# A transformer block with two attention branches, gated projections and an FFN

A Trainium2 kernel in Tile, and a series of changes to it. Each change is traced through the code, then its result is given.

The kernel projects x to q, k, v and gates, runs softmax and stick-breaking attention over eight head pairs, applies gated projections, adds the residual, normalises, and runs a feed-forward network. Operands are split into high and low parts by `split`, and each product on the Tensor engine is the sum of three or four part products in PSUM banks. Large products use seven-product block schemes, whose sums and differences run largely on Vector and whose copies run largely on Scalar. In the printed lines, the SBUF tiles of 1024 columns come from tagged slots (`gt`, `op`, `xt`, `bw` and others) that a later tile takes once every access to the earlier one is done; q, k, v and intermediate results pass through DRAM tiles. The framework derives the semaphores from the tracked reads and writes, and `tc.keep_in_program_order` holds chosen instructions at their place in the code.

## The inputs

The reference program's inputs, by name, type and shape:

~~~text
x: float32 [1, 1024, 1024]
w_in: float32 [1, 1024, 5120]
b_gate: float32 [1, 2048]
rel_bias: float32 [1, 8, 513]
w_proj_a: float32 [1, 512, 1024]
w_proj_b: float32 [1, 512, 1024]
w_out: float32 [1, 1024, 1024]
ln1_g: float32 [1, 1024]
ln1_b: float32 [1, 1024]
w_ffn_in: float32 [1, 1024, 5632]
w_ffn_out: float32 [1, 2816, 1024]
ln2_g: float32 [1, 1024]
ln2_b: float32 [1, 1024]
~~~

## The kernel

This version passes the check below. Parts that the changes do not touch are left out, as marked.

~~~python
from contextlib import ExitStack
import numpy as np
import concourse.bacc as _bacc
import concourse.bass as bass
import concourse.tile as tile
from concourse import bass_utils, mybir
from concourse.masks import make_identity
from concourse._compat import with_exitstack
F32 = mybir.dt.float32
F32R = mybir.dt.float32r
AF = mybir.ActivationFunctionType
ALU = mybir.AluOpType
PSUM = bass.MemoryType.PSUM
DRAM = bass.MemoryType.DRAM
P = 128
S = 1024
D = 1024
KT = D // P
DH = 64
N_PAIR = 4
N_REL = 513
D_FF = 2816
NF = D_FF // P
ALPHA = 2.0 ** 0.25
EPS = 1e-5
BIG = 1e30
HW = 512
LO, HI = slice(0, HW), slice(HW, 2 * HW)
LAG = 2
LEAD = ((6, 8, 9, 9, 10, 10, 11, 11, 12, 12, 13, 13), (7, 8, 9, 9, 10, 10, 11, 11, 12, 12, 13, 14))
FILL = (18, 18, 18, 18, 18, 18, 18, 34, 40, 40, 39, 39, 40, 38, 38, 38)
AHEAD = 8
SLOTS = dict(bw=9, pt=4, yt=3, qs=2, kh=2, kl=2, v=2, gt=3, kp=4, op=8, xt=16)
BANKS = dict(mm=2, sc=2, tr=3, pv=1)
@with_exitstack
def hybrid_trunk_kernel(ctx: ExitStack, tc, x, xt, w_first, w_v, w_in, b_gate, rel_bias, w_proj,
                        w_out, ln1_g, ln1_b, w_ffn_in, w_ffn_out, ln2_g, ln2_b, out):
    nc = tc.nc
    cst = ctx.enter_context(tc.tile_pool(name="cst", bufs=1))
    sml = ctx.enter_context(tc.tile_pool(name="sml", bufs=4))
    ps = ctx.enter_context(tc.tile_pool(name="ps", bufs=1, space=PSUM))
    dr = ctx.enter_context(tc.tile_pool(name="dr", bufs=1, space=DRAM))
    pool = ctx.enter_context(tc.tile_pool(name="slots", bufs=1))
    def slot(tag, name, dtype=F32):
        return pool.tile([P, 1024], dtype, tag=tag, name=name, bufs=SLOTS[tag])
    turn_of = {}
    def cycle(tags, name, dtype=F32):
        turn_of[tags] = turn_of.get(tags, -1) + 1
        return slot(tags[turn_of[tags] % len(tags)], name, dtype)
    QKV = ("qs", "kh", "kl", "v")
    def bank(tag, name):
        return ps.tile([P, HW], F32, tag=tag, name=name, bufs=BANKS[tag])
    def dram(name, n):
        return [dr.tile([P, 1024], F32, name=f"{name}{i}") for i in range(n)]
# ... lines 55 to 57 left out
    ident = cst.tile([P, P], F32, name="ident")
    make_identity(nc, ident)
    neghalf = cst.tile([P, 1], F32, name="neghalf")
    nc.gpsimd.memset(neghalf, -0.5)
    bg = cst.tile([P, 16], F32, name="bg")
    q_dr = [dr.tile([2 * P, S], F32, name=f"q_dr{i}") for i in range(8)]
    k_dr = [dr.tile([2 * P, S], F32, name=f"k_dr{i}") for i in range(8)]
    v_dr = [dr.tile([P, 8192], F32, name=f"v_dr{i}") for i in range(2)]
# ... lines 66 to 70 left out
    SEVEN = [(f0, f0 + 2) for f0 in (2, 6, 10, 14)]
    ORDER = (1, 2, 6, 5, 7, 3, 4)
    s_dr = [[dram(f"s_dr{g}_{hf}_", 7) for hf in range(2)] for g in range(4)]
    rel_dr = dr.tile([8, 896], F32, name="rel_dr")
    def split(dst_h, dst_l, src):
        return (nc.scalar.copy(dst_h, src),
                nc.vector.tensor_tensor(dst_l, src, dst_h.bitcast(F32), ALU.subtract))
    def mm3(acc, pairs):
        n = len(pairs)
        i = 0
        for lh, ll, rh, rl in pairs:
            mm(acc, lh, rh, start=(i == 0), stop=False)
            mm(acc, lh, rl, start=False, stop=False)
            i += 1
            mm(acc, ll, rh, start=False, stop=(i == n))
    def prep_left(W, nm, src, tag="op", raw="gt"):
        L = W["L"] = slot(raw, f"wL{nm}")
        dma(L, src)
        W["hl"] = split_w(L, f"wl{nm}", tag)
    def split_w(raw, nm, tag):
        h = slot(tag, f"{nm}h", F32R)
        l = slot(tag, f"{nm}l", F32R)
        split(h, l, raw)
        return h, l
    def prep_right(W, nm, src, tag, tag_a=None):
        W["R"] = slot("gt", f"wR{nm}")
        dma(W["R"], src)
        right_sums_b(W, nm, tag)
        right_sums_a(W, nm, tag_a or tag)
    def right_sums_b(W, nm, tag):
        sub = ALU.subtract
        L, R = W["L"], W["R"]
# ... lines 103 to 109 left out
    def right_sums_a(W, nm, tag):
        R, ta = W["R"], W["ta"]
        nc.vector.tensor_tensor(ta[:, HI], R[:, HI], R[:, LO], ALU.subtract)
        W["ha"] = split_w(ta, f"wa{nm}", tag)
    def prep_last(W, nm, tag):
        c = slot(tag, f"wc{nm}", F32R)
        split(c[:, LO], c[:, HI], W["R"][:, HI])
        W["c"] = c
    def product(acc, W, ops, p, first):
        if p == 3:
            wh, wl = W["c"][:, LO], W["c"][:, HI]
# ... lines 121 to 130 left out
    added = []
    def pair_steps(nm, W, ops, c, done, xtag="mm"):
        st = {}
        def begin(key, tag, p):
            st[key] = bank(tag, f"{key}{nm}")
            product(st[key], W, ops, p, True)
        def add(dst, src):
            added[:] = [nc.vector.tensor_tensor(dst, src, dst, ALU.add)]
        def p1():
            begin("sx", xtag, 1)
            nc.scalar.copy(c("11"), st["sx"])
        def p2():
            begin("sy", "sc", 2)
            add(c("11"), st["sy"])
            done("11", None)
        def p6():
            product(st["sx"], W, ops, 6, False)
            nc.scalar.copy(c("12"), st["sx"])
        def p5():
            begin("sz", "sc", 5)
            nc.scalar.copy(c("22"), st["sz"])
        def p7():
            product(st["sx"], W, ops, 7, False)
            add(c("22"), st["sx"])
            done("22", None)
        def p3():
            product(st["sz"], W, ops, 3, False)
            add(c("12"), st["sz"])
            done("12", None)
        def p4():
            product(st["sx"], W, ops, 4, False)
            done("21", st["sx"])
# ... lines 163 to 167 left out
    V_AT = 5
    work.insert(V_AT, ("v",))
    N_GATE, N_SQUASHED = 5, 4
    work += [("g", j, 24 + j, 32 + j) for j in range(N_GATE)]
    Wa = [dict() for _ in work]
    def left(i):
        prep_left(Wa[i], f"p{i}", w_in[work[i][2]])
    def right(i):
        prep_right(Wa[i], f"p{i}", w_in[work[i][3]], "op")
        prep_last(Wa[i], f"p{i}", "kp")
# ... lines 178 to 186 left out
    def x_part(k, cs):
        return xraw[k][:, cs]
    warm = cst.tile([P, 256], F32, name="warm")
# ... lines 190 to 199 left out
    def x_in(ks, cs):
        for k in ks:
            dma(xraw[k][:, cs], xt[int(cs == HI), k])
    def split_x(k, cs):
        return split(xh[k][:, cs], xl[k][:, cs], x_part(k, cs))
    def in_order(instructions):
        for ins in instructions:
            tc.keep_in_program_order(ins)
# ... lines 208 to 211 left out
    for j in range(4):
        cs = (LO, HI)[j % 2]
        in_order(split(*(t[:, cs] for t in w0hl[j // 2]), w0raw[j // 2][:, cs]))
        for k in (2 * j, 2 * j + 1):
            in_order(split_x(k, LO))
# ... lines 217 to 219 left out
    def s_sums(kt):
        a_lo, a_hi, b_lo, b_hi = (x_part(k, cs) for k in (kt, kt + 4) for cs in (LO, HI))
        s24 = slot("kp", f"s24_{kt}")
        put = nc.vector.tensor_tensor
        put(b_hi, a_hi, b_hi, ALU.add)
        put(s24[:, LO], b_hi, a_lo, ALU.subtract)
        put(s24[:, HI], b_lo, s24[:, LO], ALU.subtract)
        put(b_lo, a_lo, a_hi, ALU.subtract)
        split(*sops["s24", kt], s24)
    def s13_split(kt, cs, src):
        split(*(t[:, cs] for t in sops["s13", kt]), x_part(kt + 4, src))
    def s_op(nm, half):
        return [tuple(t[:, half] for t in sops[nm, kt]) for kt in range(4)]
    ops_x = {1: [(xh[k][:, LO], xl[k][:, LO]) for k in range(4)],
             2: [(xh[k][:, LO], xl[k][:, LO]) for k in range(4, 8)],
             4: [(xh[k][:, HI], xl[k][:, HI]) for k in range(4, 8)],
             5: s_op("s13", LO), 7: s_op("s13", HI), 6: s_op("s24", LO), 3: s_op("s24", HI)}
    def small_inputs():
        rel_sb = cycle(QKV, "rel_sb")[0:8, 0:896]
        rel_in = cycle(QKV, "rel_in")[0:8, 0:N_REL]
        dma(rel_in, rel_bias)
        nc.vector.tensor_copy(rel_sb[:, 383:896], rel_in[:, ::-1])
        nc.vector.tensor_copy(rel_sb[:, 0:383], rel_in[:, 512:513].to_broadcast([8, 383]))
        dma(rel_dr, rel_sb)
        dma(bg, b_gate)
    def store_hl(d, hi, lo):
        parts = d.rearrange("(h n p) c -> n h p c", h=2, n=2)
        for n, t in enumerate((hi.bitcast(F32), lo)):
            dma(parts[n], t)
    def project_plain(i):
        pair = work[i][1]
        accs = {(side, half.start): bank("pv" if side and half == HI else "tr",
                                         f"plain{side}_{half.start}")
                for half in (LO, HI) for side in range(2)}
        def part(side, half, k, first, last):
            o = (k // 2 % 2) * HW + side * 2 * P + (k % 2) * P
            wh, wl = (t[:, o:o + P] for t in w0hl[k // 4])
            for n, (lw, rx) in enumerate(((wh, xh), (wh, xl), (wl, xh))):
                mm(accs[side, half.start], lw, rx[k][:, half], start=(first and n == 0),
                   stop=(last and n == 2))
        for k in range(KT):
            for side in range(2):
                part(side, LO, k, k == 0, k == KT - 1)
        for side in range(2):
            for k in order_k:
                part(side, HI, k, k == 0, k == KT - 1)
        def take():
            for side, (scale, d) in enumerate(((-0.125, q_dr), (1.0, k_dr))):
                h = cycle(("qs", "kl"), f"hi{side}_{i}", F32R)
                t = cycle(("qs", "kl"), f"lo{side}_{i}")
                for half in (LO, HI):
                    acc = accs[side, half.start]
                    nc.scalar.activation(h[:, half], acc, AF.Copy, scale=scale)
                    nc.vector.scalar_tensor_tensor(t[:, half], acc, scale,
                                                   h[:, half].bitcast(F32),
                                                   ALU.mult, ALU.subtract)
                store_hl(d[pair], h, t)
        return take
    def project(i):
        kind, pair = work[i][:2]
        tl = {}
        def tile_of(side):
            if side not in tl:
                tl[side] = cycle(("qs", "kl") if i < 3 and side == "1" else QKV, f"c{side}_{i}")
            return tl[side]
        def c(name):
            return tile_of(name[1])[:, (LO, HI)[int(name[0]) - 1]]
        def out_qk(side):
            scale = (-0.125 if pair < 4 else 0.125) if side == "1" else 1.0
            t = tl[side]
            h = cycle(QKV, f"hi{side}_{i}", F32R)
            nc.scalar.activation(h, t, AF.Copy, scale=scale)
            nc.vector.scalar_tensor_tensor(t, t, scale, h.bitcast(F32), ALU.mult, ALU.subtract)
            d = (q_dr, k_dr)[side == "2"]
            store_hl(d[pair], h, t)
        def out_g(side):
            col = (int(side) - 1) * 8 + pair
            if pair < N_SQUASHED:
                nc.scalar.activation(tl[side], tl[side], AF.Sigmoid, bias=bg[:, col:col + 1])
            dma(g_dr[2 * pair + int(side) - 1], tl[side])
        out = dict(qk=out_qk, g=out_g)[kind]
        def done(name, acc):
            if name == "21":
                nc.scalar.copy(c("21"), acc)
                out("1")
            elif name == "12":
                out("2")
# ... lines 307 to 320 left out
    def v_prepare(p):
        put, sub = nc.vector.tensor_tensor, ALU.subtract
        v_ops[p] = []
        for h in range(2):
            X, U, Z, Y = (v_src[n][h] for n in range(4))
# ... lines 326 to 338 left out
    def v_steps():
        bx, by, tiles = [None] * 4, [None] * 4, {}
        def spread(ap):
            return ap.rearrange("p (n c) -> p n c", n=8)
        def tile_of(name, j):
            if (name, j) not in tiles:
                tiles[name, j] = cycle(QKV, f"vc{name}_{j}")
            o = spread(tiles[name, j])
            return o[:, :, 0:DH].bitcast(F32R), o[:, :, DH:P]
        def done(name, j, src):
            hi, lo = tile_of(name, j)
            split(hi, lo, src)
            br, t = int(name in ("12", "22")), j + 4 * int(name[0] == "2")
            dma(v_dr[br][:, t * 1024:(t + 1) * 1024], tiles[name, j])
# ... lines 353 to 386 left out
    def aside_work(i):
        if i == 2:
            small_inputs()
        if i in (2, 6):
            sum_wo(i // 6)
        if i >= len(work) - 9:
            store_proj(i - len(work) + 9)
    def run_pairs(steps, left, right, also=lambda i: None, first=2, aside=lambda i: None,
                  then=lambda: None, wide=None, then_right=None):
        n = len(steps)
# ... lines 397 to 400 left out
        for i in range(n):
# ... lines 402 to 418 left out
            also(i)
    def begin_w(srcs, name, raw, hl, lo_eng, in_turn=False):
        r = raw(f"wr_{name}")
        srcs = srcs if isinstance(srcs, list) else [(slice(0, 1024), srcs)]
        for cs, src in srcs:
            ins = dma(r[:, cs], src)
            if in_turn:
                tc.keep_in_program_order(ins)
        def end(tied=False):
            hi = hl(f"wh_{name}", F32R)
            lo = hl(f"wl_{name}", F32R)
            for ins in (nc.scalar.copy(hi, r),
                        lo_eng.tensor_tensor(lo, r, hi.bitcast(F32), ALU.subtract)):
                if tied:
                    tc.keep_in_program_order(ins)
            return hi, lo
        return end
    def load_w(*args):
        return begin_w(*args)()
# ... lines 438 to 451 left out
    def store_proj(i):
        br, cc = divmod(i, 4)
        take = lambda name, dtype=F32: cycle(QKV, name, dtype)
        srcs = [(cs, w_proj[2 * cc + j][:, br * HW:(br + 1) * HW])
                for j, cs in enumerate((LO, HI))]
        for d, t in zip(wp_dr[i], load_w(srcs, f"proj{i}", take, take, nc.vector)):
            dma(d, t.bitcast(F32))
    def of(tag):
        return lambda name, dtype=F32: slot(tag, name, dtype)
    def begin_gate(i, lo_eng):
        return begin_w(w_in[24 + (i % 2) * 8 + i // 2], f"g{i}", of("op"), of("op"), lo_eng)
    def gate(i, w, half_way, freed=None):
        gt = slot("gt", f"gate{i}")
        acc = [bank("mm", f"gps{i}_{hf}") for hf in range(1 if freed is None else 2)]
        def part(hf, k):
            ks = slice(k * P, (k + 1) * P)
            for j, (lw, rx) in enumerate(((w[0], xh), (w[0], xl), (w[1], xh))):
                mm(acc[hf], lw[:, ks], rx[k][:, (LO, HI)[hf]], start=(k == j == 0),
                   stop=(k == KT - 1 and j == 2))
                yield 1.0
        def take(hf):
            nc.scalar.copy(gt[:, (LO, HI)[hf]], acc[hf])
# ... lines 474 to 481 left out
        else:
# ... lines 483 to 487 left out
            for hf in range(2):
# ... lines 489 to 493 left out
                freed(6 + 2 * hf)
        dma(g_dr[i], gt)
    def left_again(i):
        Wa[i]["L"] = slot("gt", f"wLp{i}")
        dma(Wa[i]["L"], w_in[work[i][2]])
    take = project_plain(0)
    s_sums(0)
    s_sums(1)
    left(2)
    Wa[1]["R"] = slot("gt", "wRp1")
    dma(Wa[1]["R"], w_in[work[1][3]])
    take()
# ... lines 506 to 509 left out
    def rest_of_start():
        right_sums_a(Wa[1], "p1", "op")
        for kt in range(4):
            s13_split(kt, LO, HI)
        for kt in range(4):
            s13_split(kt, HI, LO)
        prep_last(Wa[1], "p1", "kp")
    def right_or_v(i):
        if i + 1 == V_AT:
            v_load()
            v_prepare(1)
        else:
            right(i + 1)
    run_pairs([v_steps() if i == V_AT else project(i) for i in range(1, len(work))],
              lambda i: left(i + 1) if i > 2 else left_again(3) if i == 2 else None,
              right_or_v, first=3, then=rest_of_start, also=aside_work, wide=V_AT - 1, then_right=2)
    first_gate = 2 * N_GATE
    first_w = begin_gate(first_gate, nc.vector)()
    def load_qk(hd):
        i, h = hd["i"], hd["h"]
        n = 2 * i + h
        q, k = (d[i][h * P:(h + 1) * P] for d in (q_dr, k_dr))
        for key, part in (("qs", None), ("kh", 0), ("kl", DH)):
            t = hd[key] = slot(key, f"{key}{n}", F32R)
            if part is None:
                dma(t.bitcast(F32), q)
            else:
                for half in (slice(0, DH), slice(DH, P)):
                    dma(t[half].bitcast(F32), k[part:part + DH])
        if hd["br"] == 0:
            hd["end_bias"] = rel_bias_tile(hd)
    def load_v(hd):
        n = 2 * hd["i"] + hd["h"]
        t = slot("v", f"v{n}", F32R)
        hd["v"] = t.rearrange("p (t c) -> p t c", t=8)
        src = v_dr[n // 8].rearrange("p (t n c) -> p n t c", t=8, n=8)
        dma(hd["v"].bitcast(F32), src[:, n % 8])
    def scores(name, hd, b, c0, n):
        q = hd["qs"][:, b * P:(b + 1) * P]
        ksl = slice(b * P + c0, b * P + c0 + n)
        sc = bank("sc", name)
        mm(sc[:, 0:n], q, hd["kh"][:, ksl], start=True, stop=False)
        mm(sc[:, 0:n], q, hd["kl"][:, ksl], start=False, stop=True)
        return sc
    def weight_tiles(nm, g):
        if g == 0:
            return [slot("bw", f"w_{nm}_{i}") for i in range(4)]
        t = [slot("bw", f"w_{nm}_{i}") for i in range(2)]
        return [t[0][:, 0:512], t[0][:, 512:896], t[1][:, 0:256], t[1][:, 256:384]]
    def rel_bias_tile(hd):
        head = hd["n"]
        braw = slot("kp", f"braw{head}")
        src = rel_dr[head:head + 1, 0:640]
        dma(braw[:, 0:640],
            bass.AP(tensor=src.tensor, offset=src.offset, ap=[[1, P], [1, 640]]))
        def end(tied=True):
            bias = hd["bias"] = slot("kp", f"bias{head}")
            ins = nc.scalar.activation(bias[:, 0:640], braw[:, 0:640][:, ::-1], AF.Copy, scale=-1.0)
            if tied:
                tc.keep_in_program_order(ins)
            eng = nc.vector if tied else nc.gpsimd
            eng.memset(bias[0:DH, 576:640], BIG)
            eng.memset(bias[DH:P, 0:DH], BIG)
        return end
    undivided = []
    def flush_soft():
        while undivided:
            undivided.pop()()
    def soft_block(hd, b, s):
# ... lines 579 to 581 left out
        st = sml.tile([P, 4], F32, name=f"st_{nm}", tag="st", bufs=8)
# ... lines 583 to 593 left out
        def divide():
            nc.vector.reciprocal(st[:, 3:4], st[:, 2:3])
            nc.gpsimd.tensor_scalar(s[:, 0:w], s[:, 0:w], st[:, 3:4], 0.0, ALU.mult, ALU.add)
        undivided.append(divide)
    aside = []
    def ident_ps():
        if not aside:
            aside.append(bank("tr", "ident_ps"))
            nc.vector.memset(aside[0], 0.0)
            nc.vector.tensor_copy(aside[0][:, 0:P], ident)
        return aside[0]
# ... lines 605 to 626 left out
    def value_steps(hd, g, wt):
# ... lines 628 to 634 left out
        for i, kb in enumerate(kbs):
# ... lines 636 to 639 left out
            def turn(kb=kb, lo_q=lo_q, hi_q=hi_q, n=n, pts=pts):
                tp = bank("tr", f"tp_{nm}_{kb}")
                for qb in range(lo_q, hi_q + 1):
                    tr(tp[:, (qb - lo_q) * P:(qb - lo_q + 1) * P],
                       wt[qb - q0][:, (kb - qb) * P:(kb - qb + 1) * P], ident)
                pt = slot("pt", f"pt_{nm}_{kb}", F32R)
                split(pt[:, 0:n], pt[:, HW:HW + n], tp[:, 0:n])
                pts.append(pt)
            def mult(i=i, kb=kb, lo_q=lo_q, n=n, pts=pts):
                v = hd["v"]
                if i == 0:
# ... lines 651 to 656 left out
                if last:
# ... lines 658 to 667 left out
                    else:
# ... lines 669 to 673 left out
                        dma(other[r, gs], both[(DH, 0)[h]:(P, DH)[h], gs])
                        def add():
                            nc.gpsimd.tensor_tensor(yt[r, gs], yt[r, gs], yv[r, gs], ALU.add)
                            if h == 1 and g == 1:
# ... lines 678 to 685 left out
    def fill_all():
# ... lines 687 to 695 left out
        def freed(k):
            if k < 4:
                ends[k] = begin_y(k)
            if 1 < k < 6:
                ends[k - 2](LO)
                pieces.append(lambda: ends[k - 2](HI))
            elif k > 5:
                pieces.pop(0)()
# ... lines 704 to 706 left out
        for cc in range(4):
# ... lines 708 to 736 left out
            if cc < 3:
                w = got.pop()
    def begin_proj(br, cc):
        hl = [slot("op", f"wy{p}{br}_{cc}", F32R) for p in "hl"]
        for d, t in zip(wp_dr[4 * br + cc], hl):
            dma(t.bitcast(F32), d)
        return lambda: hl
    def begin_gA(c):
        t = slot("gt", f"gA{c}")
        dma(t, g_dr[2 * c])
        return t
    KEEP, kept = 5, {}
    yh, yl = [None] * 8, [None] * 8
    def begin_y(i):
        raw = slot("op", f"yraw{i}")
        dma(raw, y_dr[i])
        return lambda cs: split_y(i, raw, cs)
    def split_y(i, raw, cs):
        if yh[i] is None:
            yh[i] = slot("xt", f"yh{i}", F32R)
            yl[i] = slot("xt", f"yl{i}", F32R)
        hi, lo = yh[i][:, cs], yl[i][:, cs]
        tc.keep_in_program_order(nc.scalar.copy(hi, raw[:, cs]))
        tc.keep_in_program_order(
            nc.gpsimd.tensor_tensor(lo, raw[:, cs], hi.bitcast(F32), ALU.subtract))
    def squash(t, c, br):
        col = br * 8 + c
        if c >= N_SQUASHED:
            tc.keep_in_program_order(
                nc.scalar.activation(t, t, AF.Sigmoid, bias=bg[:, col:col + 1]))
    fill = fill_all()
    state = dict(t=0.0, done=False)
    def fill_until(t):
        while state["t"] < t and not state["done"]:
            try:
                state["t"] += next(fill)
            except StopIteration:
                state["done"] = True
    heads = []
    for i in range(8):
        ytile = []
        def yt_of(i=i, ytile=ytile):
            if not ytile:
                ytile.append(slot("yt", f"yt{i}"))
            return ytile[0]
        for h in range(2):
            heads.append(dict(br=i // 4, h=h, n=(i % 4) * 2 + h, yt=yt_of, i=i))
    wunits, vsteps = [], []
    for hd in heads:
        for g in range(2):
            box = []
            for j in range(4):
                def unit(hd=hd, g=g, j=j, box=box):
                    if j == 0:
                        box.extend(weight_tiles(f"{'ab'[hd['br']]}{hd['n']}_{g}", g))
                    (soft_block, stick_block)[hd["br"]](hd, 4 * g + j, box[j])
                wunits.append(unit)
            for st in range(8 - 4 * g):
                vsteps.append((hd, g, st, box))
    wo = {}
    def begin_wo(name, raws, tag):
        ends = [begin_w((wt_dr if name in wt_dr else wo_src)[name][j], f"o{name}_{j}", of(raw),
                        of(tag), nc.vector, True) for j, raw in enumerate(raws)]
        def end():
            wo[name] = [end_j() for end_j in ends]
        return end
    def wo_op(name, kt):
        cs = (LO, HI)[kt % 2]
        return tuple(t[:, cs] for t in wo[name][kt // 2])
    wi = 0
    pend = []
    steps_of = {}
    nhead = 12
    goal = 0.0
    for hd in heads[:2]:
        load_qk(hd)
    heads[0]["end_bias"](False)
    load_v(heads[0])
    for si, (hd, g, st, box) in enumerate(vsteps):
        hidx, pos = si // nhead, si % nhead
        if hidx < 14 and pos == 8:
            load_qk(heads[hidx + 2])
            if hidx < 6:
                later.append([3, heads[hidx + 2]["end_bias"]])
        if pos == 4:
            if hidx < 15:
                load_v(heads[hidx + 1])
            else:
                next_w = begin_proj(1, 3)()
                end_11, end_21 = (begin_wo(name, raws, "xt")
                                  for name, raws in (("11", ("qs", "kh")), ("21", ("kl", "v"))))
        if hidx == 15 and pos == 10:
            end_11()
        early = hd["br"] == 0 and st == LAG - 1 and len(pend) == LAG
        if early and g == 1:
            pend.pop(0)()
        while wi < min(hidx * 8 + LEAD[hd["br"]][pos], len(wunits)):
# ... lines 834 to 853 left out
        pend.append(mult)
        wait = hd["br"] == 0 and st == LAG
        while len(pend) > LAG + wait:
            pend.pop(0)()
# ... lines 858 to 864 left out
    m_ab = [[None] * 4 for _ in range(2)]
    acc_t = []
    def quarter(q):
        return slice(q * 2 * P, (q + 1) * 2 * P)
    def m_sums(kt, a, b):
        put, sub = nc.vector.tensor_tensor, ALU.subtract
        g, (q0, q1, q2, q3) = m_first[kt], (quarter(q) for q in range(4))
        split(g[:, q2], g[:, q3], b[:, q0])
        nc.scalar.copy(raw_22[:, quarter(kt)], b[:, q1])
        put(b[:, q1], a[:, q1], b[:, q1], ALU.add)
        put(a[:, q1], a[:, q0], a[:, q1], sub)
        put(a[:, q0], b[:, q1], a[:, q0], sub)
        put(b[:, q0], b[:, q0], a[:, q0], sub)
        for n, t in enumerate((a, b)):
            o = m_ab[n][kt] = slot("bw", f"m{'ab'[n]}_{kt}", F32R)
            split(o[:, LO], o[:, HI], t[:, LO])
    def more_acc(tag):
        tt = len(acc_t)
        acc_t.append(slot(tag, f"acc{tt}"))
        dma(acc_t[tt], x[tt * P:(tt + 1) * P, :])
    def m_op(p, kt):
        if p in (1, 2):
            q = 0 if p == 1 else 2
            return m_first[kt][:, quarter(q)], m_first[kt][:, quarter(q + 1)]
        if p == 4:
            return tuple(t[:, quarter(kt)] for t in ops_22)
        o, q = {6: (m_ab[0], 0), 7: (m_ab[0], 1), 3: (m_ab[1], 0), 5: (m_ab[1], 1)}[p]
        return o[kt][:, quarter(q)], o[kt][:, quarter(q + 2)]
    m_raw = {}
    def high(c):
        t = m_high[c] = cycle(QKV, f"mo{c}", F32R)
        split(t[:, LO], t[:, HI], m_raw[c][:, HI])
    for n, c in enumerate((6, 7, 5, 4, 2, 3, 1, 0)):
        if n % 2 == 0:
            w = next_w
            if n < 6:
                next_w = begin_proj(1, (2, 1, 0)[n // 2])()
        gB = slot("kp", f"gB{c}")
        dma(gB, g_dr[2 * c + 1])
        squash(gB, c, 1)
        if c in kept:
            mA = kept[c]
        else:
            mA = slot("op", f"mA{c}")
            dma(mA, m_dr[c])
        for hf, cs in enumerate((LO, HI)):
            acc = bank(("sc", "mm")[hf], f"yBps{c}_{hf}")
            mm3(acc, [(w[0][:, ks], w[1][:, ks], yh[4 + k][:, cs], yl[4 + k][:, cs])
                      for k, ks in ((k, slice((c % 2) * HW + k * P, (c % 2) * HW + (k + 1) * P))
                                    for k in range(4))])
            nc.vector.tensor_tensor(gB[:, cs], acc, gB[:, cs], ALU.mult)
            nc.vector.tensor_tensor(mA[:, cs], gB[:, cs], mA[:, cs], ALU.add)
        m_raw[c] = mA
        if c < 4:
            m_sums(c, m_raw[c + 4], mA)
            if n > 4:
                high(last_c)
            last_c = c
        else:
            g = m_first[c - 4]
            split(g[:, quarter(0)], g[:, quarter(1)], mA[:, quarter(0)])
            high(c)
        if n == 0:
            end_21()
        elif n == 3:
            more_acc("pt")
            more_acc("pt")
        elif n == 6:
            end_t2 = begin_wo("t2", ("gt", "gt"), "op")
    end_t2()
    end_t1 = begin_wo("t1", ("gt", "bw"), "op")
    end_22 = begin_wo("22", ("gt", "gt"), "xt")
    def bcast(src, t):
        dma(t, bass.AP(tensor=src.tensor, offset=src.offset, ap=[[0, P], [1, D]]))
        return t
    def layer_norm(t, g, b, name, quick, done=lambda cs: None, n_st=2):
        st = sml.tile([P, 24], F32, name=f"bn_{name}", tag="bn")
        mv = sml.tile([P, 3], F32, name=f"mv_{name}", tag="mv")
        w = D // n_st
        for j in range(n_st):
            nc.vector.bn_stats(st[:, 6 * j:6 * j + 6], t[:, j * w:(j + 1) * w])
        nc.vector.bn_aggr(mv[:, 0:2], st[:, 0:6 * n_st])
        nc.vector.tensor_scalar(mv[:, 2:3], mv[:, 1:2], EPS, None, ALU.add)
        nc.gpsimd.tensor_tensor(mv[:, 2:3], mv[:, 2:3], neghalf, ALU.pow)
        nc.vector.scalar_tensor_tensor(t, t, mv[:, 0:1], g, ALU.subtract, ALU.mult)
        if quick:
            for cs in (LO, HI):
                nc.vector.scalar_tensor_tensor(t[:, cs], t[:, cs], mv[:, 2:3], b[:, cs],
                                               ALU.mult, ALU.add)
                done(cs)
        else:
            nc.scalar.activation(t, t, AF.Copy, scale=mv[:, 2:3])
            nc.gpsimd.tensor_tensor(t, t, b, ALU.add)
            done(slice(0, D))
    ops_1 = {p: [] for p in range(1, 8)}
    x1raw, x1low, ops_21 = [], [], []
    def x1_operands(hf, acc_t):
        for kt in range(4):
            tps = []
            for k in (kt, kt + 4):
                tp = bank("tr", f"x1ps{hf}_{k}")
                for j in range(4):
                    ins = tr(tp[:, j * P:(j + 1) * P],
                             acc_t[4 * hf + j][:, k * P:(k + 1) * P], ident)
                    if j == k == 0:
                        tc.keep_in_program_order(ins)
                tps.append(tp)
            if hf == 0:
                raw = slot("op", f"x1raw{kt}")
                for i in range(2):
                    o = slot("xt", f"x1A1{i}_{kt}", F32R)
                    split(o[:, LO], o[:, HI], tps[i])
                    nc.scalar.copy(raw[:, (LO, HI)[i]], tps[i])
                    ops_1[1 + i].append((o[:, LO], o[:, HI]))
                x1raw.append(raw)
            else:
                low = slot("kp", f"x1low{kt}")
                for i, (o, to) in enumerate(((cycle(QKV, f"x1A21_{kt}", F32R), ops_21),
                                             (slot("pt", f"x1A22_{kt}", F32R), ops_1[4]))):
                    split(o[:, LO], o[:, HI], tps[i])
                    nc.scalar.copy(low[:, (LO, HI)[i]], tps[i])
                    to.append((o[:, LO], o[:, HI]))
                x1low.append(low)
        if hf == 0:
            return
        put, sub = nc.vector.tensor_tensor, ALU.subtract
        def split_two(src, pa, pb, tags, kt):
            h = cycle(tags, f"x1S{pa}{pb}h_{kt}", F32R)
            l = cycle(tags, f"x1S{pa}{pb}l_{kt}", F32R)
            split(h, l, src)
            ops_1[pa].append((h[:, LO], l[:, LO]))
            ops_1[pb].append((h[:, HI], l[:, HI]))
        for kt in range(4):
            raw, low = x1raw[kt], x1low[kt]
            put(low[:, HI], low[:, LO], low[:, HI], ALU.add)
            put(low[:, LO], raw[:, LO], low[:, LO], sub)
            put(raw[:, LO], low[:, HI], raw[:, LO], sub)
            put(raw[:, HI], raw[:, HI], raw[:, LO], sub)
            split_two(raw, 6, 3, ("xt",), kt)
        for kt in range(4):
            split_two(x1low[kt], 7, 5, QKV, kt)
    g1 = bcast(ln1_g, slot("kp", "ln1g"))
    b1 = bcast(ln1_b, slot("kp", "ln1b"))
    Wf = [dict() for _ in range(NF)]
    def left_f(f):
        prep_left(Wf[f], f"f{f}", w_ffn_in[f], "bw" if f == 2 else "op")
    def right_f(f):
        prep_right(Wf[f], f"f{f}", w_ffn_in[NF + f], "bw")
        if f > 1:
            prep_last(Wf[f], f"f{f}", "op")
    def plain_half(half, x1, between=lambda: None):
        accs = []
        for key, tag in (("hl", "mm"), ("hr", "sc")):
# ... lines 1018 to 1026 left out
    def plain_rest():
        plain_half(HI, ops_21 + ops_1[4])
        dma(h_dr[0], first_h[1])
    def up_steps(f):
        tl = {}
        def c(name):
            if name == "12":
                if "h" not in tl:
                    tl["h"] = cycle(("yt", "yt", "yt", "bw"), f"h{f}")
                return tl["h"][:, LO]
            if "t" not in tl:
                tl["t"] = slot(("yt", "yt", "bw")[f] if f < 3 else "kp", f"gt{f}")
            return tl["t"][:, LO if name == "11" else HI]
        def done(name, acc):
            if name == "11":
                nc.scalar.activation(c("11"), c("11"), AF.Silu)
            elif name == "12":
                nc.vector.tensor_tensor(c("12"), c("12"), c("11"), ALU.mult)
            elif name == "21":
                h = tl["h"]
                nc.scalar.activation(h[:, HI], acc, AF.Silu)
                nc.vector.tensor_tensor(h[:, HI], h[:, HI], c("22"), ALU.mult)
                if f in pair_of:
                    h_tiles[f] = h
                    if f % 2:
                        pieces.extend(left_sums(f - 1))
                else:
                    dma(h_dr[f], h)
        return pair_steps(f"f{f}", Wf[f], ops_1, c, done, "pv" if f == 2 else "mm")
    pair_of = {f + d: (g, i) for g, fs in enumerate(SEVEN) for i, f in enumerate(fs)
               for d in range(2)}
    h_tiles, pieces = {}, []
    def left_sums(f):
        g, i = pair_of[f]
        a, b = h_tiles.pop(f), h_tiles.pop(f + 1)
        def out(p, src):
            def piece():
                o = slot("op", f"sl{f}_{p}", F32R)
                o4 = o.rearrange("p (t k c) -> p t k c", t=2, k=2)
                split(o4[:, :, 0, :], o4[:, :, 1, :], src.rearrange("p (t c) -> p t c", t=2))
                for hf, cs in enumerate((LO, HI)):
                    dma(s_dr[g][hf][ORDER.index(p)][:, i * HW:(i + 1) * HW],
                        o[:, cs].bitcast(F32))
            return piece
        def put(dst, in0, in1, op):
            return lambda: nc.vector.tensor_tensor(dst, in0, in1, op)
        a_lo, a_hi, b_lo, b_hi = a[:, LO], a[:, HI], b[:, LO], b[:, HI]
        return [out(1, a_lo), out(4, b_hi),
                put(b_hi, a_hi, b_hi, ALU.add), put(a_hi, a_lo, a_hi, ALU.subtract),
                out(5, b_hi), put(a_lo, b_hi, a_lo, ALU.subtract), out(2, b_lo),
                out(7, a_hi), put(b_lo, b_lo, a_lo, ALU.subtract), out(6, a_lo), out(3, b_lo)]
    def next_piece(i):
        if pieces:
            pieces.pop(0)()
    def take_in(tt, cs, acc, scale=ALPHA):
        nc.vector.scalar_tensor_tensor(acc_t[tt][:, cs], acc_t[tt][:, cs], scale, acc,
                                       ALU.mult, ALU.add)
    def norm_1(tt, quick):
        layer_norm(acc_t[tt], g1, b1, f"1_{tt}", quick)
        dma(x1_dr[tt], acc_t[tt])
    bx, by = {}, {}
    for p in (1, 2, 6, 5, 3, 7, 4):
        first = p in (1, 2, 5)
        name = {1: "11", 2: "21", 3: "22", 4: "t4", 5: "t1", 6: "t2", 7: "t3"}[p]
        t0, cs, scale = {1: (0, LO, ALPHA), 2: (0, LO, 1.0), 6: (0, HI, ALPHA), 5: (2, HI, ALPHA),
                         3: (0, HI, 1.0), 7: (2, HI, 1.0), 4: (2, LO, ALPHA)}[p]
        for j in range(2):
            accs = by if p in (2, 5, 3) else bx
            if first:
                accs[j] = bank({1: "mm", 2: "sc", 5: "tr"}[p], f"ops{p}_{j}")
            for kt in range(4):
                lh, ll = (t[:, j * P:(j + 1) * P] for t in m_op(p, kt))
                wh, wl = wo_op(name, kt)
                for n, (a, b) in enumerate(((lh, wh), (lh, wl), (ll, wh))):
                    mm(accs[j], a, b, start=(first and kt == n == 0), stop=(kt == 3 and n == 2),
                       skip_group_check=True)
            take_in(t0 + j, cs, accs[j], scale)
            if p in (3, 4):
                norm_1(t0 + j, False)
        if p == 1:
            high(last_c)
            end_t1()
            end_t3 = begin_wo("t3", ("gt", "bw"), "op")
        elif p == 2:
            end_22()
            end_t4 = begin_wo("t4", ("gt", "gt"), "op")
            ops_22 = [slot("yt", f"m22{q}", F32R) for q in "hl"]
            split(*ops_22, raw_22)
            for _ in range(2):
                more_acc("pt")
        elif p == 6:
            end_t3()
        elif p == 5:
            end_t4()
        elif p == 3:
            for tag in ("yt", "yt", "yt", "bw"):
                more_acc(tag)
            end_12 = begin_wo("12", ("gt", "gt"), "xt")
    left_f(0)
    R0 = slot("gt", "wRf0")
    dma(R0, w_ffn_in[NF])
    Wf[0]["hr"] = split_w(R0, "wrf0", "bw")
    left_f(1)
    right_f(1)
    for hf, cs in enumerate((LO, HI)):
        for tt in range(4, 8):
            acc = bank(("mm", "sc")[hf], f"ops{tt}_{hf}")
            o = (tt - 4) * P
            pairs = []
            for blk in range(2):
                for kt in range(4):
                    t = m_high[(kt + 4, kt)[blk]]
                    pairs.append((t[:, o:o + P], t[:, HW + o:HW + o + P],
                                  *wo_op(f"{blk + 1}{hf + 1}", kt)))
            mm3(acc, pairs)
            take_in(tt, cs, acc)
            if hf == 0 and tt == 5:
                end_12()
            if hf == 1:
                norm_1(tt, tt > 5)
                if tt == 4:
                    x1_operands(0, acc_t)
        if hf == 0:
            left_f(2)
    first_h = []
    def second_half():
        x1_operands(1, acc_t)
        first_h.extend(slot("yt", n) for n in ("gt0", "h0"))
    plain_half(LO, ops_1[1] + ops_1[2], second_half)
    prep_last(Wf[1], "f1", "op")
    run_pairs([up_steps(f) for f in range(1, NF)], lambda i: left_f(i + 1) if i > 1 else None,
              lambda i: right_f(i + 1), first=2, aside=next_piece, then=plain_rest)
    acc_t = [slot("op", f"x1_{tt}") for tt in range(8)]
    def load_plain(f0, f1, tags):
        hs = []
        take = lambda name, dtype: cycle(tags, name, dtype)
        for f in range(f0, f1):
            hs.append(load_w(h_dr[f], f"h{f}", of("gt"), take, nc.vector) +
                      load_w(w_ffn_out[f * P:(f + 1) * P, :], f"fo{f}", of("gt"), take,
                             nc.vector))
        return hs
    def down_plain(hs, tt, evac, cuts=((0, HW), (HW, D))):
        ts_ = slice(tt * P, (tt + 1) * P)
        for n, (c0, c1) in enumerate(cuts):
            cs = slice(c0, c1)
            acc = bank(("mm", "tr", "sc")[n], f"fps{hs[0][0].name}_{tt}_{n}")[:, 0:c1 - c0]
            mm3(acc, [(hh[:, ts_], hl[:, ts_], oh[:, cs], ol[:, cs]) for hh, hl, oh, ol in hs])
            evac(acc_t[tt][:, cs], acc)
    def add_to(dst, acc):
        nc.vector.tensor_tensor(dst, acc, dst, ALU.add)
    def right_sums(g, Ws, tags):
        def take(name):
            return cycle(tags, name, F32R)
        def split_to(W, key, src, nm):
            W[key] = take(f"{nm}h"), take(f"{nm}l")
            split(*W[key], src)
        def load(f, tag, cs):
            t = slot(tag, f"wd{tag}{f}")
            for j, dst in enumerate((LO, HI)):
                dma(t[:, dst], w_ffn_out[(f + j) * P:(f + j + 1) * P, cs])
            return t
        sub = ALU.subtract
        put = nc.vector.tensor_tensor
        for f, W in zip(SEVEN[g], Ws):
            L, R = load(f, "gt", LO), load(f, "yt", HI)
# ... lines 1192 to 1206 left out
    def load_left(g, hf):
        ls = {}
        for n, p in enumerate(ORDER):
            t = ls[p] = cycle(LEFT, f"sd{g}_{hf}_{p}", F32R)
            dma(t.bitcast(F32), s_dr[g][hf][n])
        return ls
# ... lines 1213 to 1241 left out
    LEFT = ("bw",) * 4 + ("kp",) + ("bw",) * 5 + ("kp",) * 3
# ... lines 1243 to 1270 left out
def granules(w):
    k, n = w.shape[0] // P, w.shape[1] // P
    return np.ascontiguousarray(w.reshape(k, P, n, P).transpose(2, 1, 0, 3).reshape(n, P, k * P))
# ... lines 1274 to 1292 left out
def kernel(**inputs):
# ... lines 1294 to 1296 left out
    ap = {n: nc.dram_tensor(f"in_{n}_dram", a.shape, mybir.dt.from_np(a.dtype),
                            kind="ExternalInput").ap() for n, a in arrs.items()}
    o = nc.dram_tensor("out_0_dram", (1, S, D), F32, kind="ExternalOutput").ap()
# ... lines 1300 to 1305 left out
~~~

## The check

Each version is built for the chip and then run in the instruction-level simulator with its race detector on. The run must end, and the outputs must be finite and agree with the reference within bounds. A version can fail by a data race (a PSUM bank conflict among them), a semaphore race, a deadlock, NaN or inf, wrong values, a read of memory that it has not written, or a refusal by the build. The simulator fills memory that was never written with NaN and refuses most reads of bytes that still belong to an earlier tile. Tile gives a tile its slot at its first write; tiles of one tag take their slots in the order in which the code first writes them, while other ready work may be reordered; a deadlock over slots is found when the kernel is built.

## Change 1, to the kernel above

~~~diff
--- before.py
+++ after.py
@@ -798,7 +798,7 @@
         ends = [begin_w((wt_dr if name in wt_dr else wo_src)[name][j], f"o{name}_{j}", of(raw),
                         of(tag), nc.vector, True) for j, raw in enumerate(raws)]
         def end():
-            wo[name] = [end_j() for end_j in ends]
+            wo[name] = [end_j(True) for end_j in ends]
         return end
     def wo_op(name, kt):
         cs = (LO, HI)[kt % 2]
@@ -1079,8 +1079,8 @@
         if pieces:
             pieces.pop(0)()
     def take_in(tt, cs, acc, scale=ALPHA):
-        nc.vector.scalar_tensor_tensor(acc_t[tt][:, cs], acc_t[tt][:, cs], scale, acc,
-                                       ALU.mult, ALU.add)
+        t = acc_t[tt][:, cs]
+        tc.keep_in_program_order(nc.vector.scalar_tensor_tensor(t, t, scale, acc, ALU.mult, ALU.add))
     def norm_1(tt, quick):
         layer_norm(acc_t[tt], g1, b1, f"1_{tt}", quick)
         dma(x1_dr[tt], acc_t[tt])
@@ -1122,6 +1122,7 @@
             for tag in ("yt", "yt", "yt", "bw"):
                 more_acc(tag)
             end_12 = begin_wo("12", ("gt", "gt"), "xt")
+    end_12()
     left_f(0)
     R0 = slot("gt", "wRf0")
     dma(R0, w_ffn_in[NF])
~~~

The change ties the copies made by each `begin_wo` end and the `take_in` instructions to program order, and adds an `end_12()` call before `left_f(0)`, keeping the call at `hf == 0 and tt == 5`. Two things are to be checked: whether every tile that each `end_12()` call reads or writes in `gt` and `xt` can get its slot, and whether the tied instructions admit an order without a cycle.

`begin_wo("12", ("gt", "gt"), "xt")` loads two raws into two of the three `gt` slots. The first `end_12()` writes four `xt` tiles beside the twelve of "11", "21" and "22", 16 of 16. No matmul reads those four, because the second call replaces `wo["12"]`, so the second call finds `xt` slots. The raws differ: both calls read them, so both stay in `gt` until the second call's copies have run, after `tt == 5`. One slot is left. The left raw of f = 1 takes it and keeps it, since `right_sums_b` needs `L, R = W["L"], W["R"]`. The right raw has no slot.

The order now closes. `right_sums_a` subtracts halves of that right raw on Vector. `take_in` for 4 and 5 stands behind this in the code and is tied there, so both `mm` banks stay full and `tt == 6` cannot start. The second call's Vector subtractions are tied behind both `take_in`. Thus the right raw waits for the "12" raws, these for the tied subtractions, the subtractions for `take_in`, and `take_in` for the right raw.

Verdict: it deadlocks.

Result: the version deadlocked.

~~~text
DeadlockException: Deadlock detected!
Tile wRf1_7690 (needed by I-7691, InstDMACopy from kernel.py::97) is waiting for a slot of tag 'gt' of pool 'slots' (bufs=3); all of that tag's slots are held by wLf1_7684, wr_o12_0_7586, wr_o12_1_7588.
Tile ops6_0_7766 (needed by I-7767, InstMatmult from kernel.py::82) is waiting for a slot of tag 'mm' of pool 'ps' (bufs=2); all of that tag's slots are held by ops4_0_7706, ops5_0_7732.
If the tiles on a line above must be live at the same time, raise bufs= for their tag or give some of them another tag.
  line 1301, in kernel: with tile.TileContext(nc) as tc:
~~~

## Change 2, to the kernel above

~~~diff
--- before.py
+++ after.py
@@ -798,7 +798,7 @@
         ends = [begin_w((wt_dr if name in wt_dr else wo_src)[name][j], f"o{name}_{j}", of(raw),
                         of(tag), nc.vector, True) for j, raw in enumerate(raws)]
         def end():
-            wo[name] = [end_j() for end_j in ends]
+            wo[name] = [end_j(True) for end_j in ends]
         return end
     def wo_op(name, kt):
         cs = (LO, HI)[kt % 2]
@@ -1079,8 +1079,8 @@
         if pieces:
             pieces.pop(0)()
     def take_in(tt, cs, acc, scale=ALPHA):
-        nc.vector.scalar_tensor_tensor(acc_t[tt][:, cs], acc_t[tt][:, cs], scale, acc,
-                                       ALU.mult, ALU.add)
+        t = acc_t[tt][:, cs]
+        tc.keep_in_program_order(nc.vector.scalar_tensor_tensor(t, t, scale, acc, ALU.mult, ALU.add))
     def norm_1(tt, quick):
         layer_norm(acc_t[tt], g1, b1, f"1_{tt}", quick)
         dma(x1_dr[tt], acc_t[tt])
@@ -1122,12 +1122,7 @@
             for tag in ("yt", "yt", "yt", "bw"):
                 more_acc(tag)
             end_12 = begin_wo("12", ("gt", "gt"), "xt")
-    left_f(0)
-    R0 = slot("gt", "wRf0")
-    dma(R0, w_ffn_in[NF])
-    Wf[0]["hr"] = split_w(R0, "wrf0", "bw")
-    left_f(1)
-    right_f(1)
+    end_12()
     for hf, cs in enumerate((LO, HI)):
         for tt in range(4, 8):
             acc = bank(("mm", "sc")[hf], f"ops{tt}_{hf}")
@@ -1140,8 +1135,13 @@
                                   *wo_op(f"{blk + 1}{hf + 1}", kt)))
             mm3(acc, pairs)
             take_in(tt, cs, acc)
-            if hf == 0 and tt == 5:
-                end_12()
+            if hf == 0 and tt == 4:
+                left_f(0)
+                R0 = slot("gt", "wRf0")
+                dma(R0, w_ffn_in[NF])
+                Wf[0]["hr"] = split_w(R0, "wrf0", "bw")
+                left_f(1)
+                right_f(1)
             if hf == 1:
                 norm_1(tt, tt > 5)
                 if tt == 4:
~~~

The change ties the `begin_wo` copies and `take_in` to program order, calls `end_12()` before the last-half loop, and moves the first FFN operand loads after `tt == 4`. Two things are to be checked: whether the tied copies in `end_12` get `xt` slots without waiting on later work, and whether `Wf[0]` and `Wf[1]` get their `gt`, `op` and `bw` slots before their readers need them.

`xt` has 16 slots. "11" and "21" hold eight, a high and a low tile for each of two raws. The other eight held `yh[4]` to `yh[7]` and `yl[4]` to `yl[7]`, last read by `mm3` in the loop over `c`. "22" takes four of these after p = 2, and `end_12()` takes the last four. Its raws were begun after p = 3, when `end_t4()` had already read the earlier `gt` raws. The tied copies therefore wait only on earlier code.

`end_12()` is the last reader of its two `gt` raws and now stands before `left_f(0)`, so all three `gt` slots come free; `right_sums_b` needs the two raws of f = 1 together, which fits. In `op`, t3 and t4 are last read at p = 7 and p = 4, before the loop. In `bw`, the eight `m_ab` tiles are last read at p = 7, which leaves only the last `acc` tile of nine. `take_in` for `tt == 5` is tied behind this Vector work, but that work needs no later release. `plain_half` and `up_steps(1)` read the operands after the loop.

Verdict: it passes the check.

Result: the version passed the check.

## Change 3, on top of change 2

~~~diff
--- before.py
+++ after.py
@@ -243,9 +243,8 @@
         dma(rel_dr, rel_sb)
         dma(bg, b_gate)
     def store_hl(d, hi, lo):
-        parts = d.rearrange("(h n p) c -> n h p c", h=2, n=2)
         for n, t in enumerate((hi.bitcast(F32), lo)):
-            dma(parts[n], t)
+            dma(d[n * P:(n + 1) * P], t)
     def project_plain(i):
         pair = work[i][1]
         accs = {(side, half.start): bank("pv" if side and half == HI else "tr",
@@ -528,14 +527,10 @@
     def load_qk(hd):
         i, h = hd["i"], hd["h"]
         n = 2 * i + h
-        q, k = (d[i][h * P:(h + 1) * P] for d in (q_dr, k_dr))
-        for key, part in (("qs", None), ("kh", 0), ("kl", DH)):
+        for key, d, parts in (("qs", q_dr, (0, P)), ("kh", k_dr, (0, 0)), ("kl", k_dr, (P, P))):
             t = hd[key] = slot(key, f"{key}{n}", F32R)
-            if part is None:
-                dma(t.bitcast(F32), q)
-            else:
-                for half in (slice(0, DH), slice(DH, P)):
-                    dma(t[half].bitcast(F32), k[part:part + DH])
+            for half, o in zip((slice(0, DH), slice(DH, P)), parts):
+                dma(t[half].bitcast(F32), d[i][o + h * DH:o + (h + 1) * DH])
         if hd["br"] == 0:
             hd["end_bias"] = rel_bias_tile(hd)
     def load_v(hd):
@@ -933,11 +928,14 @@
             end_t2 = begin_wo("t2", ("gt", "gt"), "op")
     end_t2()
     end_t1 = begin_wo("t1", ("gt", "bw"), "op")
-    end_22 = begin_wo("22", ("gt", "gt"), "xt")
+    end_t3 = begin_wo("t3", ("gt", "gt"), "op")
+    ops_22 = [slot("xt", f"m22{q}", F32R) for q in "hl"]
+    split(*ops_22, raw_22)
+    more_acc("pt")
     def bcast(src, t):
         dma(t, bass.AP(tensor=src.tensor, offset=src.offset, ap=[[0, P], [1, D]]))
         return t
-    def layer_norm(t, g, b, name, quick, done=lambda cs: None, n_st=2):
+    def layer_norm(t, g, b, name, quick, done=lambda cs: None, n_st=2, cuts=(LO, HI)):
         st = sml.tile([P, 24], F32, name=f"bn_{name}", tag="bn")
         mv = sml.tile([P, 3], F32, name=f"mv_{name}", tag="mv")
         w = D // n_st
@@ -948,7 +946,7 @@
         nc.gpsimd.tensor_tensor(mv[:, 2:3], mv[:, 2:3], neghalf, ALU.pow)
         nc.vector.scalar_tensor_tensor(t, t, mv[:, 0:1], g, ALU.subtract, ALU.mult)
         if quick:
-            for cs in (LO, HI):
+            for cs in cuts:
                 nc.vector.scalar_tensor_tensor(t[:, cs], t[:, cs], mv[:, 2:3], b[:, cs],
                                                ALU.mult, ALU.add)
                 done(cs)
@@ -1078,14 +1076,16 @@
     def next_piece(i):
         if pieces:
             pieces.pop(0)()
+    taken = []
     def take_in(tt, cs, acc, scale=ALPHA):
         t = acc_t[tt][:, cs]
-        tc.keep_in_program_order(nc.vector.scalar_tensor_tensor(t, t, scale, acc, ALU.mult, ALU.add))
-    def norm_1(tt, quick):
-        layer_norm(acc_t[tt], g1, b1, f"1_{tt}", quick)
+        taken[:] = [nc.vector.scalar_tensor_tensor(t, t, scale, acc, ALU.mult, ALU.add)]
+        tc.keep_in_program_order(taken[0])
+    def norm_1(tt):
+        layer_norm(acc_t[tt], g1, b1, f"1_{tt}", True, cuts=(slice(0, D),))
         dma(x1_dr[tt], acc_t[tt])
     bx, by = {}, {}
-    for p in (1, 2, 6, 5, 3, 7, 4):
+    for p in (1, 2, 6, 5, 7, 3, 4):
         first = p in (1, 2, 5)
         name = {1: "11", 2: "21", 3: "22", 4: "t4", 5: "t1", 6: "t2", 7: "t3"}[p]
         t0, cs, scale = {1: (0, LO, ALPHA), 2: (0, LO, 1.0), 6: (0, HI, ALPHA), 5: (2, HI, ALPHA),
@@ -1102,26 +1102,25 @@
                        skip_group_check=True)
             take_in(t0 + j, cs, accs[j], scale)
             if p in (3, 4):
-                norm_1(t0 + j, False)
+                norm_1(t0 + j)
         if p == 1:
             high(last_c)
             end_t1()
-            end_t3 = begin_wo("t3", ("gt", "bw"), "op")
+            end_22 = begin_wo("22", ("gt", "bw"), "xt")
         elif p == 2:
-            end_22()
-            end_t4 = begin_wo("t4", ("gt", "gt"), "op")
-            ops_22 = [slot("yt", f"m22{q}", F32R) for q in "hl"]
-            split(*ops_22, raw_22)
-            for _ in range(2):
-                more_acc("pt")
+            more_acc("pt")
         elif p == 6:
             end_t3()
+            end_t4 = begin_wo("t4", ("gt", "gt"), "op")
         elif p == 5:
+            end_22()
+            end_12 = begin_wo("12", ("gt", "bw"), "xt")
+            for _ in range(3):
+                more_acc("yt")
+        elif p == 7:
             end_t4()
         elif p == 3:
-            for tag in ("yt", "yt", "yt", "bw"):
-                more_acc(tag)
-            end_12 = begin_wo("12", ("gt", "gt"), "xt")
+            more_acc("bw")
     end_12()
     for hf, cs in enumerate((LO, HI)):
         for tt in range(4, 8):
@@ -1136,14 +1135,15 @@
             mm3(acc, pairs)
             take_in(tt, cs, acc)
             if hf == 0 and tt == 4:
-                left_f(0)
-                R0 = slot("gt", "wRf0")
-                dma(R0, w_ffn_in[NF])
-                Wf[0]["hr"] = split_w(R0, "wrf0", "bw")
-                left_f(1)
-                right_f(1)
+                with tc.issue_after(taken[0].ins):
+                    left_f(0)
+                    R0 = slot("gt", "wRf0")
+                    dma(R0, w_ffn_in[NF])
+                    Wf[0]["hr"] = split_w(R0, "wrf0", "bw")
+                    left_f(1)
+                    right_f(1)
             if hf == 1:
-                norm_1(tt, tt > 5)
+                norm_1(tt)
                 if tt == 4:
                     x1_operands(0, acc_t)
         if hf == 0:
~~~

The change stores q and k as whole high and low blocks, reorders products, weight loads and slots around `ops_22`, uses one norm path, and puts FFN loads under `issue_after`. Two things are to be checked: whether `load_qk` reads the rows that `store_hl` wrote for each head, and whether `xt`, `gt` and `bw` slots free in the order the new `begin_wo`, `ops_22` and `more_acc` sequence needs.

`store_hl` writes `hi` to rows 0 to 127 and `lo` to rows 128 to 255. For head h, `load_qk` reads 64 rows at `o + h * DH`. With parts `(0, P)`, `qs` gets the high rows on partitions 0 to 63 and the low rows on 64 to 127. `(0, 0)` puts the high rows of k on both halves of `kh`, and `(P, P)` the low rows on both halves of `kl`. Each partition meets its own dimension.

In `gt`, t1 and t3 hold 1 + 2 of three slots; `end_t1()` precedes the "22" load, `end_t3()` the t4 load and `end_22()` the "12" load, each keeping the count at three. In `bw`, eight `m_ab` tiles leave one slot, which the second raws of t1, "22" and "12" take in turn; the last `acc` tile follows p = 7, the last reader of `m_ab[0]`. In `xt`, "11", "21", "22" and `ops_22` make 14. `end_12()` needs four: two are unused, and two come from `ops_22`, last read at p = 4, earlier in the code. Product 7 adds to `bx` and product 3 to `by`, so their new order changes no sum, and each `acc` tile still has its last `take_in` before its norm.

Verdict: it passes the check.

Result: the version passed the check.

## Change 4, to the kernel above

~~~diff
--- before.py
+++ after.py
@@ -243,9 +243,10 @@
         dma(rel_dr, rel_sb)
         dma(bg, b_gate)
     def store_hl(d, hi, lo):
-        parts = d.rearrange("(h n p) c -> n h p c", h=2, n=2)
-        for n, t in enumerate((hi.bitcast(F32), lo)):
-            dma(parts[n], t)
+        for h in range(2):
+            rows = slice(h * DH, (h + 1) * DH)
+            dma(d[h * P:h * P + DH], hi[rows].bitcast(F32))
+            dma(d[h * P + DH:(h + 1) * P], lo[rows])
     def project_plain(i):
         pair = work[i][1]
         accs = {(side, half.start): bank("pv" if side and half == HI else "tr",
@@ -798,7 +799,7 @@
         ends = [begin_w((wt_dr if name in wt_dr else wo_src)[name][j], f"o{name}_{j}", of(raw),
                         of(tag), nc.vector, True) for j, raw in enumerate(raws)]
         def end():
-            wo[name] = [end_j() for end_j in ends]
+            wo[name] = [end_j(True) for end_j in ends]
         return end
     def wo_op(name, kt):
         cs = (LO, HI)[kt % 2]
@@ -1079,8 +1080,8 @@
         if pieces:
             pieces.pop(0)()
     def take_in(tt, cs, acc, scale=ALPHA):
-        nc.vector.scalar_tensor_tensor(acc_t[tt][:, cs], acc_t[tt][:, cs], scale, acc,
-                                       ALU.mult, ALU.add)
+        t = acc_t[tt][:, cs]
+        tc.keep_in_program_order(nc.vector.scalar_tensor_tensor(t, t, scale, acc, ALU.mult, ALU.add))
     def norm_1(tt, quick):
         layer_norm(acc_t[tt], g1, b1, f"1_{tt}", quick)
         dma(x1_dr[tt], acc_t[tt])
@@ -1122,6 +1123,7 @@
             for tag in ("yt", "yt", "yt", "bw"):
                 more_acc(tag)
             end_12 = begin_wo("12", ("gt", "gt"), "xt")
+    end_12()
     left_f(0)
     R0 = slot("gt", "wRf0")
     dma(R0, w_ffn_in[NF])
@@ -1140,8 +1142,6 @@
                                   *wo_op(f"{blk + 1}{hf + 1}", kt)))
             mm3(acc, pairs)
             take_in(tt, cs, acc)
-            if hf == 0 and tt == 5:
-                end_12()
             if hf == 1:
                 norm_1(tt, tt > 5)
                 if tt == 4:
~~~

The change splits each `store_hl` into four DMAs, ties the `begin_wo` copies and `take_in` to program order, and moves `end_12()` ahead of `left_f(0)`. Two things are to be checked: whether the four DMAs fill the rows of `q_dr` and `k_dr` that `load_qk` expects, and whether the tied copies in `end_12` find their `xt` slots free without waiting on later work.

For h = 0 the DMAs write `hi[0:64]` to rows 0 to 63 and `lo[0:64]` to rows 64 to 127. For h = 1 they write partitions 64 to 127 to rows 128 to 191 and 192 to 255. The 256 rows are each written once. `load_qk` slices `d[i][h * P:(h + 1) * P]`, so `qs` receives 64 high rows over 64 low rows; `k[part:part + DH]` gives high rows at part 0 for `kh` and low rows at part `DH` for `kl`. The layout matches.

"11" and "21" hold eight of the 16 `xt` slots. The eight of `yh[4]` to `yl[7]` were last read by `mm3` in the loop over `c`; "22" takes four and `end_12()` four. All those reads stand earlier, so the tied copies wait on no later work. The copies and subtractions of `end_12()` are also the only readers of the two `gt` raws, which leave before `left_f(0)`. The raws of f = 1, which `right_sums_b` needs together, then fit in three slots, and their `op` and `bw` slots come from t3, t4 and `m_ab`, all last read in the loop over `p`, so `take_in`, tied behind `right_f(1)`, can proceed.

Verdict: it passes the check.

Result: the version passed the check.

## Change 5, on top of change 4

~~~diff
--- before.py
+++ after.py
@@ -243,10 +243,9 @@
         dma(rel_dr, rel_sb)
         dma(bg, b_gate)
     def store_hl(d, hi, lo):
-        for h in range(2):
-            rows = slice(h * DH, (h + 1) * DH)
-            dma(d[h * P:h * P + DH], hi[rows].bitcast(F32))
-            dma(d[h * P + DH:(h + 1) * P], lo[rows])
+        parts = d.rearrange("(h n p) c -> n h p c", h=2, n=2)
+        for n, t in enumerate((hi.bitcast(F32), lo)):
+            dma(parts[n], t)
     def project_plain(i):
         pair = work[i][1]
         accs = {(side, half.start): bank("pv" if side and half == HI else "tr",
@@ -899,7 +898,7 @@
         if n % 2 == 0:
             w = next_w
             if n < 6:
-                next_w = begin_proj(1, (2, 1, 0)[n // 2])()
+                next_w = begin_proj(1, (2, 0, 1)[n // 2])()
         gB = slot("kp", f"gB{c}")
         dma(gB, g_dr[2 * c + 1])
         squash(gB, c, 1)
@@ -909,7 +908,7 @@
             mA = slot("op", f"mA{c}")
             dma(mA, m_dr[c])
         for hf, cs in enumerate((LO, HI)):
-            acc = bank(("sc", "mm")[hf], f"yBps{c}_{hf}")
+            acc = bank("sc", f"yBps{c}_{hf}")
             mm3(acc, [(w[0][:, ks], w[1][:, ks], yh[4 + k][:, cs], yl[4 + k][:, cs])
                       for k, ks in ((k, slice((c % 2) * HW + k * P, (c % 2) * HW + (k + 1) * P))
                                     for k in range(4))])
~~~

The change returns `store_hl` to two rearranged DMAs, alters the order in which `begin_proj` prefetches weights, and puts both halves of `yBps` in `sc` banks. Two things are to be checked: whether `w` holds the `wp_dr` block belonging to each `c` when `mm3` reads it, and whether the two `sc` banks are released in time for each new accumulation.

The loop visits `c` as 6, 7, 5, 4, 2, 3, 1, 0, and `w` changes at even n. `store_proj` fills block cc from `w_proj[2 * cc + j]`, so a given `c` needs block c // 2: 3, then 2, then 1, then 0. Block 3 is loaded before the loop, and n = 0 prefetches entry 0 of `(2, 0, 1)`, block 2. At n = 2 the prefetch is block 0, which becomes `w` at n = 4 for c = 2 and 3. At n = 4 it is block 1, which serves c = 1 and 0. `ks` depends on `c` only through `c % 2`, so c = 2, 3, 1, 0 are multiplied with the weights of 0, 1, 3, 2.

Both halves of `yBps` now use `sc`, which has two banks. Vector reads each `acc` in the multiply with `gB`, and that releases the bank for the next half, so no wait closes a circle there.

All tiles are written and ordered, so neither a race nor a missing write arises. Four of the eight chunks of `mA` carry the wrong projection into `m_sums`, `high` and the output.

Verdict: it gives wrong values.

Result: the version gave wrong values.

~~~text
output 0 (1, 1024, 1024): relative error 1.268e-01 (under 2e-2 is asked for); farthest at (0, 983, 781): 12.768001556396484 for 7.1519951820373535
~~~

## Change 6, on top of change 4

~~~diff
--- before.py
+++ after.py
@@ -243,10 +243,9 @@
         dma(rel_dr, rel_sb)
         dma(bg, b_gate)
     def store_hl(d, hi, lo):
-        for h in range(2):
-            rows = slice(h * DH, (h + 1) * DH)
-            dma(d[h * P:h * P + DH], hi[rows].bitcast(F32))
-            dma(d[h * P + DH:(h + 1) * P], lo[rows])
+        parts = d.rearrange("(h n p) c -> n h p c", h=2, n=2)
+        for n, t in enumerate((hi.bitcast(F32), lo)):
+            dma(parts[n], t)
     def project_plain(i):
         pair = work[i][1]
         accs = {(side, half.start): bank("pv" if side and half == HI else "tr",
~~~

The change replaces the four row-block DMAs in `store_hl` with two DMAs, one for `hi` and one for `lo`, through a rearranged view of the destination. Two things are to be checked: whether `parts[n]` places each row of `hi` and `lo` where `load_qk` reads it, and whether the tracked writes through that view order every later load from `q_dr` and `k_dr`.

The view `"(h n p) c -> n h p c"` with h = 2 and n = 2 sends index (n, h, p) to row 128h + 64n + p of the 256 rows. `parts[0]` has 2 × 64 rows, and partition 64h + p of `hi` fills row 128h + p. `parts[1]` puts the same partition of `lo` in row 128h + 64 + p. `load_qk` takes `d[i][h * P:(h + 1) * P]`: 64 high rows, then 64 low rows. That is what `qs` holds, and `k[part:part + DH]` with part 0 and 64 picks the high rows for `kh` and the low rows for `kl`. The blocking is on the DRAM side, while the SBUF side steps partitions in dim 0 only, as the Trainium skill's DMA page requires.

`q_dr` and `k_dr` are tiles of the `dr` pool, and the view still names the same tile. The framework records both DMAs as writes of it, so a load that overlaps them waits for their completion. The two views share no row, so neither store has to follow the other.

Verdict: it passes the check.

Result: the version passed the check.

## Change 7, on top of change 2

~~~diff
--- before.py
+++ after.py
@@ -243,9 +243,10 @@
         dma(rel_dr, rel_sb)
         dma(bg, b_gate)
     def store_hl(d, hi, lo):
-        parts = d.rearrange("(h n p) c -> n h p c", h=2, n=2)
-        for n, t in enumerate((hi.bitcast(F32), lo)):
-            dma(parts[n], t)
+        for h in range(2):
+            rows = slice(h * DH, (h + 1) * DH)
+            dma(d[h * P:h * P + DH], hi[rows].bitcast(F32))
+            dma(d[h * P + DH:(h + 1) * P], lo[rows])
     def project_plain(i):
         pair = work[i][1]
         accs = {(side, half.start): bank("pv" if side and half == HI else "tr",
~~~

The change replaces the two rearranged DMAs in `store_hl` with four DMAs, each moving 64 partitions of `hi` or `lo` to a contiguous block of rows. Two things are to be checked: whether the four row ranges cover each `q_dr` and `k_dr` tile in the layout `load_qk` reads, and whether the `QKV` slots of `hi` and `lo` stay held until all four DMAs finish.

With `DH` = 64 and `P` = 128, h = 0 sends `hi[0:64]` to rows 0 to 63 and `lo[0:64]` to rows 64 to 127. h = 1 sends partitions 64 to 127 of `hi` to rows 128 to 191 and of `lo` to rows 192 to 255. Together that is 4 × 64 = 256 rows, each once. `load_qk` slices rows `h * P` to `(h + 1) * P`: all 128 of q go to `qs`, the first 64 of k go twice to `kh`, and the last 64 of k twice to `kl`. High and low rows stand where these reads look.

Each of `hi` and `lo` is read by two DMAs, one for each h. Both reads are accesses of the tile, and its release depends on all accesses, so a later `cycle` on the same tag takes the slot only after both have completed. The Trainium skill's DMA page states that the full increment of 16 means all data has landed. The four DMAs write DRAM tiles, which take no slot of the `slots` pool, so they wait on no later tile and the `QKV` slots come free.

Verdict: it passes the check.

Result: the version passed the check.
